# A change to a kernel

A Trainium2 kernel in raw Bass. Each change is traced through the code before it is run; then its result is given, and at the end why.

## The inputs

From the reference program:

~~~python
D_MODEL = 1024
BATCH = 1
SEQ = 512
DEPTH = 2
GRID_W = 64
CTX_LEN = 256
N_MOD = 9
FFN_DIM = 256 * ((8 * D_MODEL // 3 + 255) // 256)
SSD_P = 64
SSD_HEADS = D_MODEL // SSD_P
SSD_DI = SSD_HEADS * SSD_P
SSD_G = 2
SSD_N = 128
D_CONV = 5
CONV_CH = SSD_DI + 2 * SSD_G * SSD_N
CHUNK = 128
MLA_DN = 128
MLA_DR = 64
MLA_DV = 128
MLA_HEADS = D_MODEL // MLA_DV
MLA_Q_RANK = 3 * D_MODEL // 8
MLA_KV_RANK = D_MODEL // 4
GQA_HD = 64
GQA_HQ = D_MODEL // GQA_HD
GQA_HKV = GQA_HQ // 4
GQA_REP = GQA_HQ // GQA_HKV
WINDOW = 128
QBLK = 128
ROPE_BASE = 10000.0
EPS = 1e-6
N_EVEN = (DEPTH + 1) // 2
N_ODD = DEPTH // 2
_E0 = SSD_DI
_E1 = _E0 + CONV_CH
_E2 = _E1 + 2 * SSD_HEADS
_E3 = _E2 + MLA_Q_RANK
_E4 = _E3 + MLA_KV_RANK
E_SPLITS = [_E0, _E1, _E2, _E3, _E4]
E_IN = _E4 + MLA_DR
MIX_E = SSD_DI + MLA_HEADS * MLA_DV
O_SPLITS = [GQA_HQ * GQA_HD, GQA_HQ * GQA_HD + GQA_HKV * GQA_HD]
O_IN = GQA_HQ * GQA_HD + 2 * GQA_HKV * GQA_HD
F32 = jnp.float32
~~~

The reference program's inputs, by name, type and shape:

~~~text
x: float32 [1, 512, 1024]
c: float32 [1, 1024]
ctx: float32 [1, 256, 1024]
c_ctx: float32 [1024]
w_mod: float32 [2, 1024, 9216]
b_mod: float32 [2, 9216]
w_ff1_in: float32 [2, 1024, 5632]
w_ff1_out: float32 [2, 2816, 1024]
w_ff2_in: float32 [2, 1024, 5632]
w_ff2_out: float32 [2, 2816, 1024]
w_in_e: float32 [1, 1024, 3296]
conv_w: float32 [1, 5, 1536]
conv_b: float32 [1, 1536]
dt_bias: float32 [1, 2, 16]
a_log: float32 [1, 2, 16]
d_skip: float32 [1, 16]
ssd_norm: float32 [1, 1024]
mla_qa_norm: float32 [1, 384]
w_qb: float32 [1, 384, 1536]
mla_kv_norm: float32 [1, 256]
w_kvb: float32 [1, 256, 2048]
mla_qn_norm: float32 [1, 128]
mla_qr_norm: float32 [1, 64]
mla_kn_norm: float32 [1, 128]
mla_kr_norm: float32 [1, 64]
w_out_e: float32 [1, 2048, 1024]
w_in_o: float32 [1, 1024, 1536]
gqa_q_norm: float32 [1, 64]
gqa_k_norm: float32 [1, 64]
sink: float32 [1, 16]
w_out_o: float32 [1, 1024, 1024]
~~~

## The kernel

This version passes the check below. Parts that the changes do not touch are left out, as marked.

~~~python
from contextlib import ExitStack
import numpy as np
import concourse.bass as bass
from concourse import mybir
F32 = mybir.dt.float32
F32R = mybir.dt.float32r
ACT = mybir.ActivationFunctionType
ALU = mybir.AluOpType
AX = mybir.AxisListType.X
P = 128
D = 1024
DB = D // P
SEQ, CTX = 512, 256
T = SEQ + CTX
# ... lines 15 to 22 left out
MH, DN, DR, DV = 8, 128, 64, 128
QH, KVH, HD = 16, 4, 64
PART = (8, 8, 6)
RING = 4
SLOT = 8 * P
C_ID, C_ONE, C_BLK, C_UF, C_UB, C_TF, C_TB, C_MP, C_MN, C_SW, C_COS, C_SIN = (
# ... lines 29 to 31 left out
VA_MOD, VA_C, VA_CC, VA_N = 0, 72, 80, 88
VB_MOD, VB_SSD, VB_QA, VB_KV, VB_QN, VB_KN, VB_QR, VB_KR, VB_GQ, VB_GK, VB_CB, VB_N = (
    0, 72, 80, 83, 85, 86, 87, 88, 89, 90, 91, 103)
VC_N = 60
# ... lines 36 to 67 left out
        items.append(dict(kind="qa", i=i, start=i == 0, stop=i == 2, rope=False, t=T))
    for i in range(2):
        items.append(dict(kind="ckv", i=i, start=i == 0, stop=i == 1, rope=False, t=T))
    items.append(dict(kind="kr", i=0, start=True, stop=True, rope=True, t=T))
# ... lines 72 to 76 left out
        items.append(dict(kind="gk", i=i, start=True, stop=True, rope=True, t=T))
    for i in range(8):
        items.append(dict(kind="gq", i=i, start=True, stop=True, rope=True, t=SEQ))
# ... lines 80 to 86 left out
def build(nc, a, out):
# ... lines 88 to 90 left out
    with ExitStack() as ctx:
        def sb(name, cols):
            return ctx.enter_context(nc.sbuf_tensor(name, [P, cols], F32))
        def sem(name):
            return ctx.enter_context(nc.semaphore(name))
        ps = ctx.enter_context(nc.psum_tensor("ps", [P, 4096], F32))
        def pair(p, n=T):
            return ps[:, 1024 * p:1024 * p + n]
        def bank(b, c0=0, c1=512):
            return ps[:, 512 * b + c0:512 * b + c1]
        h_sb = sb("h_sb", DB * T)
        arena = -(-nc.sbuf_base // 32) * 32
        def at(name, first, cols, dt=F32):
            return nc.alloc_sbuf_tensor_at(name, [P, cols], dt, offset=arena + 4 * first)
        u_sb = at("u_sb", 0, 8 * T)
        big = at("big", 8 * T, 22 * T)
        mix = at("mix", 30 * T, 21 * T)
# ... lines 108 to 124 stand in the diff
        stat = sb("stat", 32)
        h = h_sb[:, :].rearrange("p (b t) -> p b t", t=T)
        u = u_sb[:, :].rearrange("p (b t) -> p b t", t=T)
        u_hi, u_lo, hid_hi, hid_lo, hid_f = (
            x[:, :].rearrange("p (b t) -> p b t", t=T) for x in (u_hi, u_lo, hid_hi, hid_lo, hid_f))
        def c_(at, n=P):
            return cst[:, at:at + n]
        ident, ones, blk64 = c_(C_ID), c_(C_ONE), c_(C_BLK)
# ... lines 133 to 172 left out
        dcb = dec[:, 192:384].rearrange("p (c h) -> p c h", c=NT)
        assert 4 * PADC + 5 * T <= 14848 and 15808 <= 21 * T
        const_in, x_in, rows_in = sem("const_in"), sem("x_in"), sem("rows_in")
        w_full = [sem(f"w_full{i}") for i in range(RING)]
        w_used = sem("w_used")
# ... lines 178 to 186 stand in the diff
        f_silu, f_prod, f_hi, f_lo = sem("f_silu"), sem("f_prod"), sem("f_hi"), sem("f_lo")
        o_res = sem("o_res")
        hn_sq, hn_raw, hn_ss, hn_ln, hn_rs, hn_n, hn_rp, hn_sin, hn_cos, hn_fin = (
            sem("hn_" + s) for s in ("sq", "raw", "ss", "ln", "rs", "n", "rp", "sin", "cos", "fin"))
        v_mm, v_done = sem("v_mm"), sem("v_done")
        at_sc, at_mk, at_m0, at_m1, at_nm, at_ex, at_sk, at_l, at_ri, at_pn, at_tr, at_pt, at_pv, at_o = (
            sem("at_" + s) for s in ("sc", "mk", "m0", "m1", "nm", "ex", "sk", "l", "ri", "pn", "tr", "pt", "pv", "o"))
        pj_ev = sem("pj_ev")
        cv_pad, cv_tap, cv_out, pad_zero = sem("cv_pad"), sem("cv_tap"), sem("cv_out"), sem("pad_zero")
        dt_abs, dt_exp, dt_ln, dt_dt, dt_da = (sem("dt_" + s) for s in ("abs", "exp", "ln", "dt", "da"))
        a_exp = sem("a_exp")
        tk_dt, tk_dtc, tk_x, tk_xc, tk_b, tk_bc = (sem("tk_" + s) for s in ("dt", "dtc", "x", "xc", "b", "bc"))
        dc_mm, dc_exp, dc_w = sem("dc_mm"), sem("dc_exp"), sem("dc_w")
        s_xw, s_mm, s_dec, s_st = sem("s_xw"), sem("s_mm"), sem("s_dec"), sem("s_st")
        g_mm, g_done = sem("g_mm"), sem("g_done")
        y_xdt, y_r, y_seg, y_exp, y_m, y_mm, y_out = (sem("y_" + s) for s in ("xdt", "r", "seg", "exp", "m", "mm", "out"))
        m_z, m_sq, m_ss, m_ln, m_rs, m_y = (sem("m_" + s) for s in ("z", "sq", "ss", "ln", "rs", "y"))
        out_t, out_c, out_st = sem("out_t"), sem("out_c"), sem("out_st")
        rk = lambda w: w.rearrange("(k p) n -> p k n", p=P)
        w_mod = [rk(a["w_mod"][l]) for l in range(2)]
# ... lines 207 to 213 left out
        class Filler:
            def __init__(self, sp):
                self.sp, self.n = sp, 0
            def put(self, parts, i=None, per=0, c=0):
                s = (self.n + c) % RING
                if i is None:
                    if self.n >= RING:
                        self.sp.wait_ge(w_used, self.n - RING + 1)
                else:
                    v = i * per + (self.n + c - RING + 1)
                    if not isinstance(v, int) or v > 0:
                        self.sp.wait_ge(w_used, v)
                for dst, src in parts(s):
                    self.sp.dma_start(dst, src).then_inc(w_full[s], 16)
                if i is None:
                    self.n += 1
        class Drainer:
            def __init__(self, eng):
                self.eng, self.n, self.landed = eng, 0, [0] * RING
            def get(self, i=None, per=0, c=0, parts=1):
                s = (self.n + c) % RING
                if i is None:
                    self.landed[s] += parts
                    self.n += 1
                    self.eng.wait_ge(w_full[s], 16 * self.landed[s])
                else:
                    self.eng.wait_ge(w_full[s], i * (16 * per // RING) + 16 * (self.landed[s] + c // RING + 1))
                return s
# ... lines 242 to 253 left out
        def block(w, k0, k, c0, m=P):
            return lambda s: [(slot(s, k, m), w[:, k0:k0 + k, bass.ds(c0, m)])]
        OUT = [(w_oute, 8, 8, T, 1, qn), (w_oute, 0, 8, T, 1, xs), (w_outo, 0, 8, SEQ, 4, go)]
        FF_NORM = [0, 2, 3, 5]
        FF_T = [T, T, T, SEQ]
        PARTS = range(len(PART))
        for i_f in range(4):
            for part in PARTS:
                OUT.append((w_ffo[i_f], sum(PART[:part]), PART[part], FF_T[i_f], FF_NORM[i_f], (i_f, part)))
        R_MLA, R_SSD, R_GQA = 0, 1, 2
        R_FF = lambda i_f, part: 3 + len(PART) * i_f + part
# ... lines 265 to 271 stand in the diff
                for dd in range(-RING, 0):
                    f.put(block(w, k0, nk, i * (RING * P) + dd * P), i, RING, dd)
            f.n += DB
        BASE, SPLIT = {}, {}
        n_ = m_ = 0
        def ff_names(i_f):
            return [x for part in PARTS for x in (("ffi", i_f, part), ("out", R_FF(i_f, part)))]
        for name, count in [(x, 0) for x in ff_names(0)] + [
# ... lines 280 to 282 left out
            BASE[name], SPLIT[name] = n_, m_
            if name[0] == "ffi":
                count = 2 * PART[name[2]]
                m_ += count
            if name[0] == "out":
# ... lines 288 to 297 stand in the diff
                dve.wait_ge(w_split_hi, i * per + (m + 1))
            b = (m % 2) * SLOT
            dve.tensor_tensor(w_lo[:, b:b + cols], ring[:, s * SLOT:s * SLOT + cols], w_hi[:, b:b + cols],
                              ALU.subtract).then_inc(w_split_lo, 1)
        def three_products(pe, p, m, k, hi, lo, t, start, stop):
            wh, wl = (w[:, (m % 2) * SLOT + P * k:(m % 2) * SLOT + P * k + P] for w in (w_hi, w_lo))
# ... lines 304 to 310 left out
        def bmod(g):
            v = va if g < 3 else vb
            return v[:, g % 3 * 24:g % 3 * 24 + 24].rearrange("p (q d) -> p q d", q=3)
        NORM_T = [T, T, T, T, T, SEQ]
        NORM_AFTER = [None, R_FF(0, 2), R_SSD, R_FF(1, 2), R_FF(2, 2), R_GQA]
        def h_ready(eng, n, d):
            if n == 0:
# ... lines 318 to 326 stand in the diff
                        act.wait_ge(n_ss, 8 * n + d - 1)
                act.activation(sqn[:, d % 2, :t], h[:, d, :t], ACT.Square).then_inc(n_sq, 1)
            act.wait_ge(n_ss, 8 * n + 8)
            if n == 0:
                act.wait_ge(eps_set, 1)
# ... lines 332 to 339 stand in the diff
            for d in range(DB):
                act.wait_ge(n_t, 8 * n + d + 1)
                src, dst = (hid_f[:, d % 2], u_hi[:, d]) if n in FF_NORM else (u[:, d], u[:, d])
                for t0, t1, s in SEGS:
                    if t0 < t:
                        x = act.activation(dst[:, t0:t1], src[:, t0:t1], ACT.Identity,
                                           bias=mod_group(n)[:, 0, d, s:s + 1])
                x.then_inc(n_u, 1)
        def pe_norm(pe, n):
            t = NORM_T[n]
            if n == 0:
                pe.wait_ge(const_in, 16)
            for d in range(DB):
                pe.wait_ge(n_sq, 8 * n + d + 1)
                for c0 in range(0, t, 512):
                    c1 = min(t, c0 + 512)
                    mm = pe.matmul(pair(3)[:, c0:c1], ones, sqn[:, d % 2, c0:c1], start=d == 0, stop=d == DB - 1)
# ... lines 357 to 364 stand in the diff
                    dst = hid_f[:, q % 2] if n in FF_NORM else u[:, q]
                    if n in FF_NORM and q >= 2:
                        dve.wait_ge(n_lo, 8 * FF_NORM.index(n) + q - 1)
                    for t0, t1, s in SEGS:
# ... lines 369 to 372 left out
                    x.then_inc(n_t, 1)
                d = q - 1
                if d >= 0 and n in FF_NORM:
                    dve.wait_ge(n_u, 8 * n + d + 1)
                    for t0, t1, s in SEGS:
                        if t0 < t:
                            x = dve.scalar_tensor_tensor(out=u_lo[:, d, t0:t1], in0=hid_f[:, d % 2, t0:t1],
# ... lines 380 to 445 stand in the diff
                for jj in range(2):
                    for up in range(2):
                        col = up * FFN + (sum(PART[:part]) + jj) * P
                        f.put(block(w_ffi[i_f], 0, 8, i * (2 * P) + col), i, 4, 2 * jj + up)
# ... lines 450 to 453 left out
        def pe_ffi(pe, dr, i_f, part):
            t, b, m = FF_T[i_f], FH[i_f, part], SPLIT["ffi", i_f, part]
            if part:
                pe.wait_ge(o_res, RES[R_FF(i_f, part - 1)] + DB)
            def body(i):
                for jj in range(2):
                    for up, sem_ in ((0, f_silu), (1, f_prod)):
# ... lines 461 to 471 left out
                        mm.then_inc(w_used, 1)
# ... lines 473 to 475 left out
            dr.passed(2 * PART[part])
        def act_ffi(act, ar, i_f, part):
            t, n, m, b = FF_T[i_f], BASE["ffi", i_f, part], SPLIT["ffi", i_f, part], FH[i_f, part]
            def body(i):
# ... lines 480 to 485 stand in the diff
                            act.wait_ge(w_used, v)
                        act_split(act, s, m + c, SLOT)
                    if not isinstance(i, int) or jj:
                        round_hidden(act, i * 2 + (jj - 1), 1 - jj, i * 2 + (b + jj), t)
                    act.wait_ge(w_used, i * 4 + (n + 2 * jj + 1))
# ... lines 491 to 495 left out
                    act.activation(hid_f[:, jj, :t], pair(jj, t), ACT.Silu).then_inc(f_silu, 1)
            body(0)
            with act.Fori(1, PART[part] // 2) as i:
                body(i)
            ar.passed(2 * PART[part])
        def round_hidden(act, j, q, done, t):
# ... lines 502 to 533 stand in the diff
                body(0)
# ... lines 535 to 540 stand in the diff
                s = ar.get()
                act.wait_ge(w_used, BASE["out", r] + d - 1)
# ... lines 543 to 550 stand in the diff
            for x in range(DB + 2):
                if x < DB:
                    dve_split(dve, dv.n % RING, SPLIT["out", r] + x, P * nk)
                    dv.n += 1
                if x == 0:
                    dve.wait_ge(w_used, b)
                    dve.wait_ge(f_silu, FH[i_f, part] + nk)
                    dve.tensor_tensor(hid_f[:, q, :t], hid_f[:, q, :t], pair(2 + q, t), ALU.mult).then_inc(f_prod, 1)
                if x == 1:
# ... lines 560 to 578 stand in the diff
                    if not isinstance(v, int) or v > 0:
                        pe.wait_ge(o_res, v)
                    if ff:
                        m = SPLIT["out", r] + dd
                        pe.wait_ge(w_split_lo, i * RING + (m + 1))
                    else:
                        s = dr.get(i, RING, dd)
                    for k in range(nk):
                        first, last = k == 0, k == nk - 1
                        if ff:
                            if first_round and dd == 0 and last:
                                pe.wait_ge(f_lo, FH[src] + nk)
                            mm = three_products(pe, dd % 2, m, k, hid_hi[:, k], hid_lo[:, k], t, first, last)
                            continue
                        for c0 in range(0, t, 512):
                            c1 = min(t, c0 + 512)
# ... lines 595 to 602 stand in the diff
        def dve_residual(dve, r, d):
            t, g = OUT[r][3:5]
            dve.wait_ge(w_used, BASE["out", r] + d + 1)
            for t0, t1, s in SEGS:
# ... lines 607 to 622 left out
        def item_chunk(it):
# ... lines 624 to 636 left out
            if kind == "qr":
                c0 = 2 * i * (DN + DR) + DN
                return lambda s: [(slot(s, 3)[:, :, 64 * e:64 * e + 64],
                                   w_qb[:, :, c0 + e * (DN + DR):c0 + e * (DN + DR) + 64]) for e in range(2)]
            c0 = HD * (8 * (i // 4) + i % 4)
# ... lines 642 to 645 left out
        def sync_items(f, m0, m1):
            for m in range(m0, m1):
                it = items[m]
                if it["kind"] == "kr":
                    src = w_ine[:, :, KR0:KR0 + DR]
                    s = f.n % RING
                    f.sp.wait_ge(w_used, f.n - RING + 1)
                    f.sp.dma_start(slot(s, 8)[:, :, 0:64], src).then_inc(w_full[s], 16)
# ... lines 654 to 656 left out
        def pe_items(pe, dr, m0, m1, norm_n):
            for q in range(m0, m1 + 2):
                if q < m1:
                    it = items[q]
                    nk, src = item_in(it)
# ... lines 662 to 678 left out
                    mm.then_inc(w_used, 1)
# ... lines 680 to 691 left out
                if m0 <= m < m1 and items[m]["rope"]:
# ... lines 693 to 696 left out
                    pe.matmul(bank(6), c_(C_SW), dst_of(it)[:, 0:SEQ], start=True, stop=True).then_inc(hn_rp, 1)
        def act_items(act, m0, m1, base):
            for q in range(m0, m1 + 1):
                if q < m1:
                    it = items[q]
                    t = it["t"]
                    act.wait_ge(w_used, base + q - m0 + 1)
                    if q >= 2:
                        act.wait_ge(hn_ss, q - 1)
                    act.activation(sqh[:, q % 2, :t], pair(q % 2, t), ACT.Square).then_inc(hn_sq, 1)
# ... lines 707 to 722 left out
        def dve_items(dve, m0, m1):
            for m in range(m0, m1):
# ... lines 725 to 734 left out
                if it["rope"]:
# ... lines 736 to 738 left out
                    dve.tensor_tensor(tmp, cst[:, C_SIN:C_SIN + SEQ], bank(6), ALU.mult).then_inc(hn_sin, 1)
# ... lines 740 to 742 left out
                    dve.tensor_tensor(d, d, tmp, ALU.add).then_inc(hn_fin, 1)
        def sync_v(f, which):
            for half in range(2):
                if which == "e":
                    src = w_kvb.rearrange("p k (h n) -> p k h n", n=DN + DV)[:, :, 4 * half:4 * half + 4, DN:DN + DV]
# ... lines 748 to 751 left out
        def pe_v(pe, dr, which):
            nk, m, src = (2, 512, ckv) if which == "e" else (8, P, u)
            off = 0 if which == "e" else 12
            for half in range(2):
                s = dr.get(parts=2 if which == "e" else 1)
                for n in range(NT):
# ... lines 758 to 765 left out
                    mm.then_inc(w_used if n == NT - 1 else v_mm, 1)
        def dve_v(dve, which):
            m, dst, base = (512, vt, BASE["v_e"]) if which == "e" else (P, gv, BASE["v_o"])
            off = 0 if which == "e" else 10
            for half in range(2):
                for n in range(NT):
                    if n < NT - 1:
                        dve.wait_ge(v_mm, off + 5 * half + n + 1)
                    else:
                        dve.wait_ge(w_used, base + half + 1)
                    dve.tensor_copy(dst[:, n, m * half:m * half + m], bank((half * NT + n) % 4, 0, m)).then_inc(v_done, 1)
        units = []
        for hh in range(MH):
            e = 64 * (hh % 2)
            for qt in range(NT):
# ... lines 781 to 783 left out
                at = 0
# ... lines 785 to 847 left out
        def act_attend(act, u0, u1):
            for q in range(u0, u1 + 2):
# ... lines 850 to 861 left out
                if u0 <= i:
# ... lines 863 to 866 left out
                    act.copy(probT[:, i % 2, :n], pair(2, n)).then_inc(at_pt, 1)
        def dve_attend(dve, u0, u1):
            for q in range(u0, u1 + 3):
                if q < u1:
# ... lines 871 to 873 left out
                    for c0, mk in x["masks"]:
                        dve.tensor_tensor(s[:, c0:c0 + P], mk, s[:, c0:c0 + P], ALU.add).then_inc(at_mk, 1)
# ... lines 876 to 888 left out
                if u0 <= i < u1:
# ... lines 890 to 892 left out
                    if x["sink"] is not None:
                        dve.wait_ge(at_sk, x["nsink"] + 1)
                        dve.tensor_tensor(ls, ls, stat[:, 12 + i % 4:13 + i % 4], ALU.add).then_inc(at_l, 1)
# ... lines 896 to 902 left out
                if u0 <= i < u1:
                    x = units[i]
                    dve.wait_ge(at_pv, i + 1)
                    dve.tensor_copy(x["out"], bank(6 + i % 2)[x["o"]:x["o"] + x["m"], 0:P]).then_inc(at_o, 1)
# ... lines 907 to 936 left out
        def act_proj(act):
            b = BASE["proj"]
            for q in range(len(PJ) + 1):
                if q < len(PJ):
                    kind, i = PJ[q]
                    act.wait_ge(w_used, b + q + 1)
                    if kind == "dt":
                        act.activation(dtw[:, 0, :], pair(0)[0:32, :], ACT.Identity, bias=dtb).then_inc(pj_ev, 1)
                    elif kind == "c":
# ... lines 946 to 949 left out
                        act.copy(pad[:, i % 2, 2:2 + SEQ], pair(q % 4)[:, 0:SEQ]).then_inc(cv_pad, 1)
                        act.copy(pad[:, i % 2, 4 + SEQ:4 + T], pair(q % 4)[:, SEQ:T]).then_inc(pj_ev, 1)
                    else:
                        act.activation(z[:, i, :], pair(q % 4), ACT.Silu).then_inc(pj_ev, 1)
                if q >= 2 and PJ[q - 1][0] == "c":
# ... lines 955 to 959 left out
                    act.activation(dst[:, SEQ:T], cv[:, i % 2, 2 + SEQ:2 + T], ACT.Silu, bias=bias).then_inc(cv_out, 1)
# ... lines 961 to 967 left out
        def dve_proj(dve):
# ... lines 969 to 977 left out
            for i in range(12):
# ... lines 979 to 983 left out
                for tap in range(5):
                    w = vc[:, 12 * tap + i:12 * tap + i + 1]
                    if tap:
                        dve.wait_ge(cv_tap, 5 * i + tap)
                        dve.scalar_tensor_tensor(out=y, in0=pad[:, i % 2, tap:tap + n], scalar=w, in1=y,
                                                 op0=ALU.mult, op1=ALU.add).then_inc(cv_tap, 1)
# ... lines 990 to 992 left out
            dve.scalar_tensor_tensor(out=dtw[:, 3, :], in0=dtw[:, 0, :], scalar=0.0, in1=dtw[:, 2, :],
                                     op0=ALU.max, op1=ALU.add).then_inc(dt_dt, 1)
# ... lines 995 to 1020 left out
        def dve_turn(dve):
            dve.wait_ge(tk_dt, 1)
            dve.tensor_copy(mix[:, 14848:15232], bank(0, 0, 384)).then_inc(tk_dtc, 1)
            for c in range(NT):
                dve.wait_ge(tk_x, c + 1)
                dve.tensor_copy(xtok[:, c, :], pair(1 + c % 2, 1024)).then_inc(tk_xc, 1)
            for c2 in range(3):
                dve.wait_ge(tk_b, c2 + 1)
                dve.tensor_copy(big[:, 20 * T + 512 * c2:20 * T + 512 * c2 + 512], bank(6 + c2 % 2)).then_inc(tk_bc, 1)
# ... lines 1030 to 1033 left out
        def pe_decay(pe):
# ... lines 1035 to 1037 left out
            pe.matmul(bank(0, 192, 384), ones, dtk[:, 1, :, :], start=True, stop=True).then_inc(dc_mm, 1)
        def act_decay(act):
            act.wait_ge(dc_mm, 1)
            act.activation(dec[:, 0:384], bank(0, 0, 384), ACT.Exp).then_inc(dc_exp, 1)
        STEPS = [(g, dr_, k) for g in range(2) for k in range(5) for dr_ in range(2)]
        def head_bc(v, n):
            return v.rearrange("p (h o) -> p h o", o=1).broadcast_to([P, v.shape[-1], n])
        def pool_states(pool, g):
            for q in range(10 * g, 10 * g + 10):
                _, dr_, k = STEPS[q]
# ... lines 1048 to 1058 left out
        def pe_states(pe, g):
            for q in range(10 * g, 10 * g + 10):
                _, dr_, k = STEPS[q]
# ... lines 1062 to 1071 left out
        def dve_states(dve, g):
            ndec = 8 * g
            for q in range(10 * g, 10 * g + 10):
                _, dr_, k = STEPS[q]
                c = ORDER[dr_][k]
                s = st[:, dr_, k, :]
                if k == 0:
                    dve.wait_ge(s_mm, q + 1)
                    dve.tensor_copy(s, bank(6 + q % 2)).then_inc(s_st, 1)
# ... lines 1081 to 1089 left out
                dve.tensor_tensor(s, s, bank(6 + q % 2), ALU.add).then_inc(s_st, 1)
# ... lines 1091 to 1102 left out
        def dve_gram(dve, g):
            for c in range(NT):
                dve.wait_ge(g_mm, NT * g + c + 1)
                for dr_, tri in ((0, C_TF), (1, C_TB)):
                    dve.tensor_tensor(gg[:, c, dr_, :], c_(tri), bank(6 + c % 2, 0, P), ALU.mult).then_inc(g_done, 1)
        YU = [(g, c, hf) for g in range(2) for c in range(NT) for hf in range(2)]
        def pool_y(pool, g):
            for v in range(12 * g, 12 * g + 12):
                _, c, hf = YU[v]
# ... lines 1112 to 1129 left out
        def pe_y(pe, g):
            for v in range(12 * g, 12 * g + 13):
                if v < 12 * g + 12:
# ... lines 1133 to 1142 left out
                    pe.matmul(bank(b + 2), ones, rr[:, v % 2, 1, :], start=True, stop=True).then_inc(y_seg, 1)
                w = v - 1
                if w >= 12 * g:
                    _, c, hf = YU[w]
# ... lines 1147 to 1152 left out
                    for pp in range(2):
                        for eo in range(2):
                            i = 2 * pp + eo
                            at = bank(6 + w % 2)[64 * eo:64 * eo + 64, P * pp:P * pp + P]
# ... lines 1157 to 1173 left out
        def dve_y(dve, g):
            for v in range(12 * g, 12 * g + 13):
                if v < 12 * g + 12:
                    _, c, hf = YU[v]
# ... lines 1178 to 1191 left out
                if w >= 12 * g:
                    _, c, hf = YU[w]
# ... lines 1194 to 1205 left out
        def act_merge(act):
# ... lines 1207 to 1212 left out
            for g in range(2):
# ... lines 1214 to 1216 left out
                act.activation(rsn, pair(2 + g), ACT.Ln, bias=eps, scale=1.0 / 512).then_inc(m_ln, 1)
# ... lines 1218 to 1245 left out
        def dve_ff(dve, dv, i_f):
            for part in PARTS:
                dve_ffi(dve, dv, i_f, part)
                dve_out_ff(dve, dv, R_FF(i_f, part))
        block_ = ctx.enter_context(nc.Block())
# ... lines 1251 to 1256 stand in the diff
                (rows[VA_MOD:VA_MOD + 72, 0, :], flat(a["b_mod"])[0]),
                (rows[VA_C:VA_C + 8, 0, :], flat(a["c"])[0]),
                (rows[VA_CC:VA_CC + 8, 0, :], a["c_ctx"].rearrange("(n p) -> n p", p=P)),
                (rows[VB_MOD:VB_MOD + 72, 1, :], flat(a["b_mod"])[1]),
                (rows[VB_SSD:VB_SSD + 8, 1, :], flat(a["ssd_norm"])[0]),
# ... lines 1262 to 1280 left out
            ]:
                sp.dma_start(dst, src, allow_slow_non_contiguous=True).then_inc(rows_in, 16)
            for n in range(NT):
                src = a["x"][0, P * n:P * n + P, :] if n < 4 else a["ctx"][0, P * (n - 4):P * (n - 3), :]
                sp.dma_start(xin[:, n, :], src).then_inc(x_in, 16)
# ... lines 1286 to 1299 left out
            for n in range(SEQ // P):
                sp.wait_ge(out_c, 2 * n + 2)
                sp.dma_start(out[P * n:P * n + P, :], xin[:, n, :]).then_inc(out_st, 16)
            sp.wait_ge(out_st, 16 * (SEQ // P))
        @block_.tensor
        def _(pe):
            dr = Drainer(pe)
            pe.wait_ge(const_in, 16)
# ... lines 1308 to 1310 left out
            mm.then_inc(vec_t, 1)
            pe.wait_ge(x_in, 16 * NT)
            for d in range(DB):
                if d >= 2:
                    pe.wait_ge(h_loaded, d - 1)
                for n in range(NT):
                    mm = pe.transpose(pair(d % 2)[:, P * n:P * n + P], xin[:, n, P * d:P * d + P], ident)
# ... lines 1318 to 1326 stand in the diff
            pe_v(pe, dr, "e")
            pe.wait_ge(v_done, 12)
            pe.wait_ge(hn_fin, ropes_to(n_even))
            pe.wait_ge(hn_n, norms_to(n_even))
            pe_attend(pe, 0, n_mla)
# ... lines 1332 to 1355 left out
            for n in range(SEQ // P):
                if n >= 2:
                    pe.wait_ge(out_c, 2 * (n - 1))
                for d in range(DB):
                    if n == 0:
                        pe.wait_ge(o_res, RES[R_FF(3, 2)] + d + 1)
                    mm = pe.transpose(pair(2 + n % 2, 1024)[:, P * d:P * d + P], h[:, d, P * n:P * n + P], ident)
# ... lines 1363 to 1378 stand in the diff
            ar.passed_v(2)
            ar.passed(DB + 21 + DB)
            act_items(act, 0, n_even, BASE["even"])
            act_attend(act, 0, n_mla)
            act_proj(act)
            act_decay(act)
            act_y(act, 0)
# ... lines 1386 to 1392 stand in the diff
            ar.passed_v(1)
# ... lines 1394 to 1400 stand in the diff
                act.wait_ge(w_used, n_)
                act.copy(xin[:, n, 0:512], pair(2 + n % 2, 1024)[:, 0:512]).then_inc(out_c, 1)
                act.copy(xin[:, n, 512:1024], pair(2 + n % 2, 1024)[:, 512:1024]).then_inc(out_c, 1)
# ... lines 1404 to 1422 stand in the diff
            dve_ff(dve, dv, 0)
            dve_norm(dve, 1)
            dve_items(dve, 0, n_even)
            dve_v(dve, "e")
# ... lines 1427 to 1444 left out
            dve_attend(dve, n_mla, len(units))
            dv.n = BASE["out", R_GQA]
            dve_out(dve, R_GQA)
            dve_norm(dve, 5)
# ... lines 1449 to 1462 stand in the diff
          "w_in_o", "gqa_q_norm", "gqa_k_norm", "sink", "w_out_o"]
def kernel(**inputs):
    import concourse.bacc as bacc
    from concourse.bass_utils import run_bass_kernel_spmd
# ... lines 1467 to 1478 left out
~~~

## The check

Each version is built for the chip and then run in the instruction-level simulator with its race detector on. The run must end, and the outputs must be finite and agree with the reference within bounds. A version can fail by a data race, a semaphore race, a deadlock, NaN or inf, wrong values, a read of memory that it has not written, or a refusal by the build. The simulator fills memory that was never written with NaN and refuses most reads of bytes that still belong to an earlier tile.

## Change 1, to the kernel above

~~~diff
--- before.py
+++ after.py
@@ -108,17 +108,16 @@
         u_hi, u_lo = at("u_hi", 0, 8 * T, F32R), at("u_lo", 8 * T, 8 * T, F32R)
         hid_hi, hid_lo = at("hid_hi", 16 * T, PART[0] * T, F32R), at("hid_lo", 24 * T, PART[0] * T, F32R)
         hid_f = at("hid_f", 32 * T, 2 * T)
-        m_in = [at(f"m_in{i}", x * T, 2 * D) for i, x in enumerate((20, 34))]
-        m_hi = [at(f"m_hi{i}", x * T, 2 * D, F32R) for i, x in enumerate((20, 34))]
-        m_sum, m_lo = at("m_sum", 37 * T, 6 * D), at("m_lo", 37 * T, 6 * D, F32R)
+        m_first = at("m_first", 20 * T, 8 * D)
+        m_in = at("m_in", 34 * T, 2 * D)
+        m_sum = at("m_sum", 37 * T, 6 * D)
         w_hi, w_lo = (at(n, 51 * T - 4 * SLOT + 2 * SLOT * i, 2 * SLOT, F32R) for i, n in enumerate(("w_hi", "w_lo")))
         sb("stretch", (arena - nc.sbuf_base) // 4 + 51 * T)
         ring = sb("ring", RING * SLOT)
-        ones_r = ctx.enter_context(nc.sbuf_tensor("ones_r", [P, 2], F32R))
         cst = sb("cst", C_ALL)
         va, vb, vc = sb("va", VA_N), sb("vb", VB_N), sb("vc", VC_N)
         mod = sb("mod", 6 * 48)
-        sc = sb("sc", 16)
+        sc, ct = sb("sc", 16), sb("ct", 16)
         small = sb("small", 64)
         dskip = sb("dskip", 8)
         sink = sb("sink", QH)
@@ -178,9 +177,10 @@
         eps_set = sem("eps_set")
         vec_t, vec_done, sc_done = sem("vec_t"), sem("vec_done"), sem("sc_done")
         xt_done, h_loaded = sem("xt_done"), sem("h_loaded")
+        c_in = sem("c_in")
         m_full = [sem("m_full0"), sem("m_full1")]
-        m_used, m_split_hi, m_split_lo, m_mm = sem("m_used"), sem("m_split_hi"), sem("m_split_lo"), sem("m_mm")
-        ones_set, mod_raw, mod_done = sem("ones_set"), sem("mod_raw"), sem("mod_done")
+        m_came = [sem(f"m_came{i}") for i in range(8)]
+        m_used, m_mm, mod_raw, mod_done = sem("m_used"), sem("m_mm"), sem("mod_raw"), sem("mod_done")
         n_sq, n_ss, n_ln, n_rs, n_t, n_u = (sem("n_" + s) for s in ("sq", "ss", "ln", "rs", "t", "u"))
         n_lo = sem("n_lo")
         w_split_hi, w_split_lo = sem("w_split_hi"), sem("w_split_lo")
@@ -265,7 +265,19 @@
         RUN = ([R_FF(0, x) for x in PARTS] + [R_MLA, R_SSD] + [R_FF(1, x) for x in PARTS]
                + [R_FF(2, x) for x in PARTS] + [R_GQA] + [R_FF(3, x) for x in PARTS])
         RES = {r: DB * i for i, r in enumerate(RUN)}
-        MODS = {(0, 0): 1, (0, 1): 2, (1, 0): 3, (2, 0): 4, (2, 1): 5}
+        MODS = {(0, 0): [(0, 2), (1, 1), (1, 0)], (0, 1): [(1, 2), (2, 1), (2, 0)], (0, 2): [(2, 2)],
+                (1, 0): [(3, 1), (3, 0), (3, 2)], (1, 1): [(4, 1), (4, 0), (4, 2)],
+                (2, 0): [(5, 1), (5, 0), (5, 2)]}
+        JOBS = [(0, 1), (0, 0)] + [x for key in sorted(MODS) for x in MODS[key]]
+        JOB = {x: i for i, x in enumerate(JOBS)}
+        PIECES, n_first = {}, 16
+        n_piece = n_first
+        for key in sorted(MODS):
+            PIECES[key] = []
+            for k in range(DB):
+                for slot_, x in enumerate(MODS[key]):
+                    PIECES[key].append((n_piece, x, k, slot_))
+                    n_piece += 1
         def sync_out(f, r):
             w, k0, nk = OUT[r][:3]
             with f.sp.Fori(1, DB // RING + 1) as i:
@@ -288,10 +300,17 @@
                 count = DB
                 m_ += 0 if name[1] < 3 else DB
             n_ += count
+        CHUNK = {}
+        for name in BASE:
+            if name[0] == "ffi":
+                CHUNK |= {SPLIT[name] + c: BASE[name] + c for c in range(2 * PART[name[2]])}
+            elif name[0] == "out" and name[1] >= 3:
+                CHUNK |= {SPLIT[name] + c: BASE[name] + c for c in range(DB)}
         FH = {(i_f, part): FB * i_f + sum(PART[:part]) for i_f in range(4) for part in PARTS}
         def act_split(act, s, m, cols, i=None, per=0):
             act.copy(w_hi[:, (m % 2) * SLOT:(m % 2) * SLOT + cols], ring[:, s * SLOT:s * SLOT + cols]).then_inc(w_split_hi, 1)
         def dve_split(dve, s, m, cols, i=None, per=0):
+            s = CHUNK[m] % RING
             if i is None:
                 dve.wait_ge(w_split_hi, m + 1)
             else:
@@ -318,9 +337,11 @@
                 eng.wait_ge(h_loaded, d + 1)
             else:
                 eng.wait_ge(o_res, RES[NORM_AFTER[n]] + d + 1)
-        def act_rstd(act, n):
+        def act_rstd(act, n, ar=None):
             t = NORM_T[n]
             for d in range(DB):
+                if ar is not None and d >= DB - 2:
+                    act_early(act, ar, FF_NORM.index(n), d - DB + 2)
                 h_ready(act, n, d)
                 if n or d >= 2:
                     if 8 * n + d - 1 > 0:
@@ -332,8 +353,8 @@
             act.activation(rsn[:, :t], pair(3, t), ACT.Ln, bias=eps, scale=1.0 / D).then_inc(n_ln, 1)
             act.wait_ge(n_ln, n + 1)
             act.activation(rsn[:, :t], rsn[:, :t], ACT.Exp, scale=-0.5).then_inc(n_rs, 1)
-        def act_norm(act, n):
-            act_rstd(act, n)
+        def act_norm(act, n, ar=None):
+            act_rstd(act, n, ar)
             act_shift(act, n)
         def act_shift(act, n):
             t = NORM_T[n]
@@ -357,8 +378,11 @@
                 mm.then_inc(n_ss, 1)
         def dve_norm(dve, n):
             t = NORM_T[n]
+            if n in FF_NORM:
+                for c in range(2):
+                    dve_early(dve, FF_NORM.index(n), c)
             dve.wait_ge(n_rs, n + 1)
-            dve.wait_ge(mod_done, n + 1)
+            dve.wait_ge(mod_done, max(JOB[n, 0], JOB[n, 1]) + 1)
             for q in range(DB + 1):
                 if q < DB:
                     h_ready(dve, n, q)
@@ -380,66 +404,67 @@
                                                          scalar=mod_group(n)[:, 0, d, s:s + 1],
                                                          in1=u_hi[:, d, t0:t1], op0=ALU.add, op1=ALU.subtract)
                     x.then_inc(n_lo, 1)
-        def pool_mod(pool, g):
-            if g in (1, 3, 4):
-                pool.wait_ge(n_t, 8 * ({1: 0, 3: 2, 4: 3}[g] + 1))
-            for k in range(DB):
-                for q in range(3):
-                    n = 24 * g + 3 * k + q
-                    if n % 24 >= 2:
-                        pool.wait_ge(m_used, n - 1)
-                    elif g > 0:
-                        pool.wait_ge(m_mm, 3 * g)
-                    pool.dma_start(m_in[g > 0][:, D * (n % 2):D * (n % 2) + D],
-                                   w_mod[g // 3][:, k, (g % 3 * 3 + q) * D:(g % 3 * 3 + q + 1) * D]).then_inc(m_full[n % 2], 16)
-        def dve_mod_sum(dve, g, k, q):
-            n = 24 * g + 3 * k + q
-            if n == 0:
-                dve.wait_ge(sc_done, 1)
-            if k:
-                dve.wait_ge(m_used, n - 2)
-            elif g:
-                dve.wait_ge(m_mm, 3 * g)
-            dve.wait_ge(m_full[n % 2], 16 * (n // 2 + 1))
-            w = m_in[g > 0][:, D * (n % 2):D * (n % 2) + D]
+        def mod_src(x, k):
+            g, q = x
+            return w_mod[g // 3][:, k, (g % 3 * 3 + q) * D:(g % 3 * 3 + q + 1) * D]
+        def pool_mod_first(pool):
+            for n in range(n_first):
+                if n >= 8:
+                    pool.wait_ge(m_used, n - 7)
+                pool.dma_start(m_first[:, D * (n % 8):D * (n % 8) + D],
+                               mod_src(JOBS[n // DB], n % DB)).then_inc(m_came[n % 8], 16)
+        def pool_mod(pool, i_f, part):
+            if part == 0:
+                pool.wait_ge(n_t, 8 * (FF_NORM[i_f] + 1))
+            for n, x, k, _ in PIECES[i_f, part]:
+                if n >= n_first + 2:
+                    pool.wait_ge(m_used, n - 1)
+                pool.dma_start(m_in[:, D * (n % 2):D * (n % 2) + D], mod_src(x, k)).then_inc(m_full[n % 2], 16)
+        def m_add(dve, w, k, slot_):
             for s in range(2):
-                at_, by = m_sum[:, D * (2 * q + s):D * (2 * q + s) + D], sc[:, 2 * k + s:2 * k + s + 1]
+                at_, by = m_sum[:, D * (2 * slot_ + s):D * (2 * slot_ + s) + D], sc[:, 2 * k + s:2 * k + s + 1]
                 if k:
                     x = dve.scalar_tensor_tensor(out=at_, in0=w, scalar=by, in1=at_, op0=ALU.mult, op1=ALU.add)
                 else:
                     x = dve.tensor_scalar(at_, w, by, None, ALU.mult)
             x.then_inc(m_used, 1)
-        def act_mod_hi(act, g, q):
-            if q == 0:
-                act.wait_ge(m_used, 24 * g + 24)
-            else:
-                act.wait_ge(m_mm, 3 * g + q)
-            act.copy(m_hi[g > 0][:, :], m_sum[:, 2 * D * q:2 * D * q + 2 * D]).then_inc(m_split_hi, 1)
-        def dve_mod_lo(dve, g, q):
-            dve.wait_ge(m_split_hi, 3 * g + q + 1)
-            dve.tensor_tensor(m_lo[:, 2 * D * q:2 * D * q + 2 * D], m_sum[:, 2 * D * q:2 * D * q + 2 * D],
-                              m_hi[g > 0][:, :], ALU.subtract).then_inc(m_split_lo, 1)
-        def pe_mod(pe, g, q):
-            pe.wait_ge(m_split_lo, 3 * g + q + 1)
+        def dve_mod_first(dve, job):
+            for k in range(DB):
+                n = DB * job + k
+                if n == 0:
+                    dve.wait_ge(sc_done, 1)
+                if k:
+                    dve.wait_ge(m_used, n)
+                dve.wait_ge(m_came[n % 8], 16 * (n // 8 + 1))
+                m_add(dve, m_first[:, D * (n % 8):D * (n % 8) + D], k, job)
+        def dve_mod_piece(dve, n, x, k, slot_, first, jobs):
+            if k:
+                dve.wait_ge(m_used, n - jobs + 1)
+            elif first:
+                dve.wait_ge(m_mm, first)
+            dve.wait_ge(m_full[n % 2], 16 * ((n - n_first) // 2 + 1))
+            m_add(dve, m_in[:, D * (n % 2):D * (n % 2) + D], k, slot_)
+        def pe_mod(pe, x, slot_, used):
+            pe.wait_ge(m_used, used)
+            q = x[1]
             for d in range(DB):
                 for s in range(2):
-                    at_ = bank(4, 2 * (16 * q + 2 * d + s), 2 * (16 * q + 2 * d + s) + 2)
-                    c0 = D * s + P * d
-                    pe.matmul(at_, m_hi[g > 0][:, c0:c0 + P], ones_r[:, :], start=True, stop=False)
-                    mm = pe.matmul(at_, m_lo[:, 2 * D * q + c0:2 * D * q + c0 + P], ones_r[:, :], start=False, stop=True)
+                    c0 = 16 * q + 2 * d + s
+                    mm = pe.matmul(bank(4, c0, c0 + 1), m_sum[:, D * (2 * slot_ + s) + P * d:D * (2 * slot_ + s) + P * d + P],
+                                   ones[:, 0:1], start=True, stop=True)
             mm.then_inc(m_mm, 1)
-        def dve_mod(dve, g):
-            dve.wait_ge(m_mm, 3 * g + 3)
-            raw = bank(4, 0, 96).rearrange("p (q d s o) -> p q d s o", q=3, d=8, s=2)
+        def dve_mod(dve, x):
+            g, q = x
+            dve.wait_ge(m_mm, JOB[x] + 1)
+            raw = bank(4, 16 * q, 16 * q + 16).rearrange("p (d s) -> p d s", s=2)
             m = mod_group(g)
-            for q in range(3):
-                for s in range(2):
-                    x = dve.scalar_tensor_tensor(out=m[:, q, :, s], in0=raw[:, q, :, s, 0],
-                                                 scalar=1.0 if q == 1 else 0.0, in1=bmod(g)[:, q, :],
-                                                 op0=ALU.add, op1=ALU.add)
-            x.then_inc(mod_raw, 1)
-            dve.wait_ge(mod_raw, g + 1)
-            dve.tensor_scalar(m[:, 2, :, :], m[:, 2, :, :], 1.0 if g % 3 == 1 else 0.5, None,
+            for s in range(2):
+                y = dve.scalar_tensor_tensor(out=m[:, q, :, s], in0=raw[:, :, s],
+                                             scalar=1.0 if q == 1 else 0.0, in1=bmod(g)[:, q, :],
+                                             op0=ALU.add, op1=ALU.add)
+            y.then_inc(mod_raw, 1)
+            dve.wait_ge(mod_raw, JOB[x] + 1)
+            dve.tensor_scalar(m[:, q, :, :], m[:, q, :, :], 0.5 if q == 2 and g % 3 != 1 else 1.0, None,
                               ALU.mult).then_inc(mod_done, 1)
         def sync_ffi(f, i_f, part):
             def body(i):
@@ -480,6 +505,8 @@
                 for jj in range(2):
                     for up in range(2):
                         c = 2 * jj + up
+                        if not part and isinstance(i, int) and not i and not jj:
+                            continue
                         s = ar.get(i, 4, c)
                         v = i * 4 + (n + c - 1)
                         if not isinstance(v, int) or v > 0:
@@ -502,32 +529,40 @@
             act.wait_ge(f_prod, done)
             dst = hid_hi[:, j:j + 1, :t] if isinstance(j, int) else hid_hi[:, bass.ds(j, 1), :t]
             act.copy(dst, hid_f[:, q:q + 1, :t]).then_inc(f_hi, 1)
+        def mods_used(i_f, part):
+            return PIECES[i_f, part][-1][0] + 1
         def dve_ffi(dve, dv, i_f, part):
-            mods = MODS.get((i_f, part))
+            pieces = PIECES.get((i_f, part))
             t, n, m, b = FF_T[i_f], BASE["ffi", i_f, part], SPLIT["ffi", i_f, part], FH[i_f, part]
+            rounds = PART[part]
+            def mods(i, jj, spot):
+                if pieces is None:
+                    return
+                u = (2 * i + jj) * 3 + spot
+                per = -(-len(pieces) // (3 * rounds))
+                jobs = len(MODS[i_f, part])
+                for piece in pieces[per * u:per * u + per]:
+                    dve_mod_piece(dve, *piece, JOB[MODS[i_f, part][0]], jobs)
             def body(i):
                 for jj in range(2):
-                    s = (dv.n + 2 * jj) % RING
-                    dve_split(dve, s, m + 2 * jj, SLOT, i, 4)
+                    if part or not isinstance(i, int) or i or jj:
+                        dve_split(dve, 0, m + 2 * jj, SLOT, i, 4)
                     j = i * 2 + (jj - 1)
                     if not isinstance(j, int) or j >= 0:
                         dve.wait_ge(w_used, i * 4 + (n + 2 * jj))
                         dve.wait_ge(f_silu, i * 2 + (b + jj))
                         q = 1 - jj
                         dve.tensor_tensor(hid_f[:, q, :t], hid_f[:, q, :t], pair(2 + q, t), ALU.mult).then_inc(f_prod, 1)
-                    if mods is not None:
-                        dve_mod_sum(dve, mods, 2 * i + jj, 0)
-                    s = (dv.n + 2 * jj + 1) % RING
-                    dve_split(dve, s, m + 2 * jj + 1, SLOT, i, 4)
-                    if mods is not None:
-                        dve_mod_sum(dve, mods, 2 * i + jj, 1)
+                    mods(i, jj, 0)
+                    if part or not isinstance(i, int) or i or jj:
+                        dve_split(dve, 0, m + 2 * jj + 1, SLOT, i, 4)
+                    mods(i, jj, 1)
                     if not isinstance(j, int) or j >= 0:
                         dve.wait_ge(f_hi, i * 2 + (b + jj))
                         d = (lambda x: x[:, j:j + 1, :t] if isinstance(j, int) else x[:, bass.ds(j, 1), :t])
                         dve.tensor_tensor(d(hid_lo), hid_f[:, q:q + 1, :t], d(hid_hi), ALU.subtract).then_inc(f_lo, 1)
-                    if mods is not None:
-                        dve_mod_sum(dve, mods, 2 * i + jj, 2)
-            if mods is not None:
+                    mods(i, jj, 2)
+            if pieces is not None:
                 for i in range(PART[part] // 2):
                     body(i)
             else:
@@ -535,6 +570,14 @@
                 with dve.Fori(1, PART[part] // 2) as i:
                     body(i)
             dv.n += 2 * PART[part]
+        def act_early(act, ar, i_f, c):
+            n = BASE["ffi", i_f, 0]
+            s = ar.get(0, 4, c)
+            if n + c > 1:
+                act.wait_ge(w_used, n + c - 1)
+            act_split(act, s, SPLIT["ffi", i_f, 0] + c, SLOT)
+        def dve_early(dve, i_f, c):
+            dve_split(dve, 0, SPLIT["ffi", i_f, 0] + c, SLOT)
         def act_out_ff(act, ar, r):
             w, k0, nk, t, g, (i_f, part) = OUT[r]
             for d in range(DB):
@@ -543,8 +586,6 @@
                 act_split(act, s, SPLIT["out", r] + d, P * nk)
                 if d == 1:
                     round_hidden(act, nk - 1, (nk - 1) % 2, FH[i_f, part] + nk, t)
-                if (i_f, part) in MODS and 1 <= d <= 3:
-                    act_mod_hi(act, MODS[i_f, part], d - 1)
         def dve_out_ff(dve, dv, r):
             w, k0, nk, t, g, (i_f, part) = OUT[r]
             b, q = BASE["out", r], (nk - 1) % 2
@@ -560,19 +601,20 @@
                     dve.wait_ge(f_hi, FH[i_f, part] + nk)
                     dve.tensor_tensor(hid_lo[:, nk - 1, :t], hid_f[:, q, :t], hid_hi[:, nk - 1, :t],
                                       ALU.subtract).then_inc(f_lo, 1)
+                jobs = MODS.get((i_f, part), [])
+                if jobs and x == 2:
+                    dve_mod(dve, jobs[0])
                 if x >= 2:
                     dve_residual(dve, r, x - 2)
-                if (i_f, part) in MODS:
-                    if 1 <= x <= 3:
-                        dve_mod_lo(dve, MODS[i_f, part], x - 1)
-                    if x == 6:
-                        dve_mod(dve, MODS[i_f, part])
+                if x == 6:
+                    for job in jobs[1:]:
+                        dve_mod(dve, job)
         def pe_out(pe, dr, r):
             w, k0, nk, t, g, src = OUT[r]
             ff = r >= 3
             if ff:
                 pe.wait_ge(f_lo, FH[src] + nk - 1)
-            mods = MODS.get(src) if ff else None
+            mods = MODS.get(src, []) if ff else []
             def body(i, first_round):
                 for dd in range(RING):
                     v = i * RING + (RES[r] + dd - 1)
@@ -595,8 +637,8 @@
                             mm = pe.matmul(pair(dd % 2)[:, c0:c1], slot(s, nk)[:, k, :],
                                            src[:, k, c0:c1], start=first, stop=last)
                     mm.then_inc(w_used, 1)
-                    if mods is not None and 2 <= i * RING + dd <= 4:
-                        pe_mod(pe, mods, i * RING + dd - 2)
+                    if i * RING + dd < len(mods):
+                        pe_mod(pe, mods[i * RING + dd], i * RING + dd, mods_used(*src))
             for i in range(DB // RING):
                 body(i, i == 0)
             dr.passed(DB)
@@ -1251,6 +1293,9 @@
         @block_.sync
         def _(sp):
             f = Filler(sp)
+            for i, src in enumerate((a["c"][0], a["c_ctx"])):
+                sp.dma_start(ct[:, 8 * i:8 * i + 8], src.rearrange("(k p) -> p k", p=P),
+                             allow_slow_non_contiguous=True).then_inc(c_in, 16)
             sp.dma_start(cst[:, :], a["shape_constants"]).then_inc(const_in, 16)
             flat = lambda x: x.rearrange("l (n p) -> l n p", p=P)
             for dst, src in [
@@ -1318,9 +1363,8 @@
                 mm.then_inc(xt_done, 1)
             pe.wait_ge(vec_done, 3)
             pe_norm(pe, 0)
-            pe.wait_ge(ones_set, 1)
-            for q in range(3):
-                pe_mod(pe, 0, q)
+            for job in range(2):
+                pe_mod(pe, JOBS[job], job, DB * (job + 1))
             pe_ff(pe, dr, 0)
             pe_norm(pe, 1)
             pe_items(pe, dr, 0, n_even, 1)
@@ -1363,16 +1407,17 @@
                 mm.then_inc(out_t, 1)
         @block_.scalar
         def _(act):
-            act.wait_ge(vec_done, 1)
+            act.wait_ge(c_in, 32)
             act.activation(sc[:, :].rearrange("p (k s) -> p s k", s=2),
-                           va[:, VA_C:VA_C + 16].rearrange("p (s k) -> p s k", s=2), ACT.Silu).then_inc(sc_done, 1)
+                           ct[:, :].rearrange("p (s k) -> p s k", s=2), ACT.Silu).then_inc(sc_done, 1)
             ar = Drainer(act)
-            act.wait_ge(const_in, 16)
-            act.copy(ones_r[:, :], ones[:, 0:2]).then_inc(ones_set, 1)
-            act_rstd(act, 0)
-            for q in range(3):
-                act_mod_hi(act, 0, q)
-            act_shift(act, 0)
+            act.wait_ge(vec_t, 1)
+            for n, (v, rn) in enumerate(((va, VA_N), (vb, VB_N), (vc, VC_N))):
+                act.copy(v[:, :], bank(7)[:, P * n:P * n + rn]).then_inc(vec_done, 1)
+            for d in range(DB):
+                act.wait_ge(xt_done, d + 1)
+                act.copy(h[:, d, :], pair(d % 2)).then_inc(h_loaded, 1)
+            act_norm(act, 0, ar)
             act_ff(act, ar, 0)
             act_norm(act, 1)
             ar.passed_items(0, n_even)
@@ -1386,7 +1431,7 @@
             act_y(act, 1)
             act_merge(act)
             for i_f in (1, 2):
-                act_norm(act, FF_NORM[i_f])
+                act_norm(act, FF_NORM[i_f], ar)
                 act_ff(act, ar, i_f)
             act_norm(act, 4)
             ar.passed_items(n_even, len(items))
@@ -1394,7 +1439,7 @@
             ar.passed(DB)
             act_items(act, n_even, len(items), BASE["odd"])
             act_attend(act, n_mla, len(units))
-            act_norm(act, 5)
+            act_norm(act, 5, ar)
             act_ff(act, ar, 3)
             for n in range(SEQ // P):
                 act.wait_ge(out_t, n + 1)
@@ -1404,19 +1449,11 @@
         @block_.vector
         def _(dve):
             dve.memset(eps, EPS).then_inc(eps_set, 1)
-            dve.wait_ge(vec_t, 1)
-            for n, (v, rn) in enumerate(((va, VA_N), (vb, VB_N), (vc, VC_N))):
-                dve.tensor_copy(v[:, :], bank(7)[:, P * n:P * n + rn]).then_inc(vec_done, 1)
-            for d in range(DB):
-                dve.wait_ge(xt_done, d + 1)
-                dve.tensor_copy(h[:, d, :], pair(d % 2)).then_inc(h_loaded, 1)
+            for job in range(2):
+                dve_mod_first(dve, job)
             dve.wait_ge(vec_done, 3)
-            for k in range(DB):
-                for q in range(3):
-                    dve_mod_sum(dve, 0, k, q)
-            for q in range(3):
-                dve_mod_lo(dve, 0, q)
-            dve_mod(dve, 0)
+            for job in range(2):
+                dve_mod(dve, JOBS[job])
             dv = Drainer(dve)
             dv.n = BASE["ffi", 0, 0]
             dve_norm(dve, 0)
@@ -1449,14 +1486,15 @@
             dve_ff(dve, dv, 3)
         @block_.gpsimd
         def _(pool):
-            for g in range(3):
-                pool_mod(pool, g)
+            pool_mod_first(pool)
+            for part in PARTS:
+                pool_mod(pool, 0, part)
             for g in range(2):
                 pool_states(pool, g)
                 pool_y(pool, g)
             pool_merge(pool)
-            for g in range(3, 6):
-                pool_mod(pool, g)
+            for i_f, part in ((1, 0), (1, 1), (2, 0)):
+                pool_mod(pool, i_f, part)
 INPUTS = ["x", "c", "ctx", "c_ctx", "w_mod", "b_mod", "w_ff1_in", "w_ff1_out", "w_ff2_in", "w_ff2_out",
           "w_in_e", "conv_w", "conv_b", "dt_bias", "a_log", "d_skip", "ssd_norm", "mla_qa_norm", "w_qb",
           "mla_kv_norm", "w_kvb", "mla_qn_norm", "mla_qr_norm", "mla_kn_norm", "mla_kr_norm", "w_out_e",
~~~

### Trace

1. Diff by hunk.
 - Memory: `m_first` at 20T (8D columns), `m_in` at 34T (2D), `m_sum` at 37T (6D); `m_hi`, `m_lo` and `ones_r` go; `ct` is added.
 - Semaphores: `c_in`, `m_came[8]` added; split and `ones_set` semaphores removed.
 - `MODS` becomes lists of (g, q); `JOBS`, `JOB`, `PIECES`, `CHUNK` are new.
 - `dve_split` takes its slot from `CHUNK`.
 - `act_early`/`dve_early` move the first two FF splits into the norm.
 - `dve_norm` waits for `mod_done` by job.
 - Modulation loads, sums, matmuls (bank 4) and `dve_mod` are per job.
 - `dve_ffi` places pieces at three spots; `act_ffi` skips two splits.
 - `dve_out_ff` runs `dve_mod(jobs[0])` at x == 2, the others at x == 6; `pe_out` runs `pe_mod` after chunks 0, 1, 2.
 - Sync loads `ct`; the `va/vb/vc` and `h` copies move to ACT; the pool order changes.

2. Layout, T = 768. `m_first` covers 15360..23552, `hid_f` 24576..26112, `m_in` 26112..28160, `m_sum` 28416..34560, `w_hi` from 39168 - 4096 = 35072. None of these meet, except that `m_first` lies over `hid_hi`/`hid_lo`. Those are written after DVE has finished both first jobs. The places of `xin`, `rows`, `sqn` and `rsn` are in omitted lines, so overlap of the larger early buffer with them cannot be decided. `m_sum` is also written earlier than before, with the same limit.

3. First jobs. Pool piece n = 8 waits `m_used >= 1`, n = 15 waits 8; eight slots, so each reuse follows its reader. DVE n = 0 waits `sc_done` and `m_came[0] >= 16`; n = 8 waits `m_came[0] >= 32`. Each slot has at most one DMA in flight, so a count of 16 is unambiguous, as the Trainium skill (DMA: Bandwidth & Descriptors) requires. `sc` is written from `ct` after `c_in >= 32`, the full total of two DMAs. This closes.

4. Later pieces. (0,0) has three jobs, numbers 16..39; (0,1) 40..63; (0,2) 64..71; (1,0) 72..95; (1,1) 96..119; (2,0) 120..143. Pool n = 16 waits `n_t >= 8`, n = 18 waits `m_used >= 17`, which frees slot 0. DVE n = 16 waits `m_mm >= 2`, then `m_full[0] >= 16`; n = 19 (k = 1, slot 0) waits `m_used >= 17`, its own previous accumulation. Last, n = 143 waits `m_used >= 141`. Counts per FFI: PART 8 gives 24 spots with one piece each; PART 6 is (0,2), which has 8 pieces over 18 spots, `per` = 1. All pieces run.

5. Does PE read complete sums? `mods_used(0,0)` = 39 + 1 = 40, and `pe_mod` waits for it after out chunk 0. DVE finished piece 39 in `dve_ffi`, so there is no cycle. Slot 0 of the next key waits `m_mm >= JOB` = 5 for (0,1), when all three jobs have been read. Matmul operands are fp32 in SBUF, `ones[:, 0:1]` is covered by `const_in`, and output is one fp32 column of bank 4. `start=True` clears bits across the bank, but no group stays open. Legal.

6. Do the early splits deadlock? For i_f = 0, n = 0, c = 0 and 1 skip the wait. Later, with n the FFI base, c = 0 waits `w_used >= n - 1` and c = 1 waits `w_used >= n`; all those chunks precede the norm in PE's program. The DVE reads ring slots by `CHUNK[m] % 4`, the slot where the chunk landed. ACT's skip and DVE's skip both cover i = 0, jj = 0, parts c = 0, 1. No hang appears. Whether `xs` or `go` shares bytes with `w_hi` while PE reads its last chunk rests on omitted lines.

7. Which gate does each residual need? Residuals of FF 0 use g = 0, q = 2. Before the change group 0 was complete before norm 0, and `dve.wait_ge(mod_done, n + 1)` covered its final write. Now the startup produces only (0,1) and (0,0), so `mod_done` = 2, and norm 0 waits max(1, 0) + 1 = 2. The gate (0,2) is job 2, made in out part (0,0).

8. DVE stream at x == 2 in out (0,0): `dve_mod(dve, jobs[0])` waits `m_mm >= 3`, writes `m[:, 2, :, s]` twice, waits `mod_raw >= 3`, then issues `dve.tensor_scalar(m[:, q, :, :], ..., 0.5 ...)` with `.then_inc(mod_done, 1)`. The next call is `dve_residual(dve, r, 0)`, whose printed wait is `dve.wait_ge(w_used, BASE["out", r] + d + 1)`.

9. Does that wait order the final gate write before its read? `w_used` comes from PE's out chunk 0, which depends on nothing after the `tensor_scalar`; indeed PE increments it before even running `pe_mod`. `mod_raw >= 3` covers only the unscaled writes. Nothing here waits `mod_done >= 3`. The body lines of the residual are partly left out, but they are unchanged, and the wait in front of them knows only `w_used`.

10. Might DVE queue order suffice? The Trainium skill (VectorE: DVE Perf Modes) states that the DRAIN does not make a same-engine read-after-write safe: a [P,1] value used as the next instruction's per-partition scalar is read stale without a semaphore. The kernel treats such pairs accordingly: `dve_mod` waits `mod_raw` between its two writes, and accumulation waits `m_used`. The gate for d = 0 is written by the immediately preceding DVE instruction. The pair is unordered on every schedule.

11. Other jobs. (1,2), job 5, is followed at x == 6 by further `dve_mod` calls whose waits on later DVE completions come long before the MLA residual. (2,2), job 8, is read only in FF 1, after norm 2 waits `mod_done >= 8`; many DVE waits intervene. Groups 3 to 5 finish at x == 6 of an earlier FF and are consumed a norm or more later. The fault is specific to (0,2).

12. Weighing: loads, counts and liveness close. The first fault likely to be met is the unfenced gate read in the first FF residual, ordered by no semaphore and visible to the race detector. Possible overlaps of early buffers would fall in the same class. The forecast is a data race, with a pass only if an omitted line supplies the ordering.

Verdict before the run: it fails with a data race (chance of passing: 14 in 100).

### Result

The version failed with a data race.

~~~text
PsumBankConflict: PSUM bank conflict (core 0): DVE READ(ps) and the earlier PE WRITE(ps) both use PSUM bank 4, partitions 0-31, and nothing orders them: the earlier instruction is PE instruction #92 and engine DVE is only synchronized with PE instructions through #83.
Prior Instruction I-1648 :  PE Matmult out=[dt.float32@ps_set+2056:[[4096, 128], [1, 1]]] in=[dt.float32@cst_set+128:[[2304, 128], [1, 1]], dt.float32@m_sum_59_set+2560:[[6144, 128], [1, 128]]] start_tensor_calc=True stop_tensor_calc=True tile_size=(128, 128) tile_position=(0, 0) 
Current Instruction I-17497 : DVE TensorScalarPtr wait:S[m_mm]>=1 out=[dt.float32@mod_set+16:[[288, 128], [2, 8]]] in=[dt.float32@ps_set+2064:[[4096, 128], [2, 8]], 1, dt.float32@va_set+8:[[88, 128], [1, 8]]] op0=AluOpType.add reverse0=False op1=AluOpType.add reverse1=False apply_transpose=False is_tensor_scalar_addr=False is_scalar_tensor_tensor=True is_tensor_tensor_scan=False negate_second_output=False 
~~~

## Trying a fix

DVE's read at `ps+2064` is job 0, (0,1): bank 4, column 16, after `m_mm` >= 1. PE's write at `ps+2056`, with `m_sum` column 2560, is job 1, (0,0), d = 4. DVE knows PE only through #83; the write is #92. The per-job wait `dve.wait_ge(m_mm, JOB[x] + 1)` set it off: disjoint columns still share the bank. Startup must wait for both jobs. `pe_out` repeats the slip after chunks 1 and 2. Waiting there for all three would deadlock: chunk 2 needs residual 0, which follows `dve_mod`. Moving jobs 1 and 2 to chunks 2 and 3 puts them behind that residual's `o_res`. Steps 9 and 10 also found the gate read unordered; a `mod_done` wait closes it.

~~~diff
--- before.py
+++ after.py
@@ -605,4 +605,5 @@
                 if jobs and x == 2:
                     dve_mod(dve, jobs[0])
+                    dve.wait_ge(mod_done, JOB[jobs[0]] + 1)
                 if x >= 2:
                     dve_residual(dve, r, x - 2)
@@ -638,6 +639,7 @@
                                            src[:, k, c0:c1], start=first, stop=last)
                     mm.then_inc(w_used, 1)
-                    if i * RING + dd < len(mods):
-                        pe_mod(pe, mods[i * RING + dd], i * RING + dd, mods_used(*src))
+                    spot = {0: 0, 2: 1, 3: 2}.get(i * RING + dd, 3)
+                    if spot < len(mods):
+                        pe_mod(pe, mods[spot], spot, mods_used(*src))
             for i in range(DB // RING):
                 body(i, i == 0)
@@ -1453,4 +1455,5 @@
                 dve_mod_first(dve, job)
             dve.wait_ge(vec_done, 3)
+            dve.wait_ge(m_mm, 2)
             for job in range(2):
                 dve_mod(dve, JOBS[job])
~~~

At startup both writes of bank 4 precede both reads. In the FF outputs, chunk 2 waits for residual 0, issued after the first read, and residual 4 waits for chunk 4 before the remaining reads at x == 6. Job order and counts stay unchanged, and no new wait closes a cycle. The remaining risk is a hidden fault: the early `w_hi` writes or the larger first buffer may overlap bytes whose places are in omitted lines. A pass is somewhat more likely than not. Chance of passing: 64 in 100.

The patched version passed the check.

The run confirms the repair as a whole; no hunk was tested alone, and the patched version was not run on a chip. It cures the conflict but gives up the early startup read. "Startup must wait for both jobs" is too strong: separate banks would also do. "After chunks 1 and 2" is false: chunk 2 already waited for `o_res`, so moving job 2 to chunk 3 adds unneeded order. That residual 0 raises `o_res` rests on left-out lines.

## Why change 1 failed

The Trainium skill's PSUM page decides the case: TensorE writing and VectorE reading one bank and quadrant at the same time raises a hardware collision error, and the colliding read mostly gets wrong data, so a run on the chip could fail or give wrong values (not run). The old wait `3 * g + 3` protected these lines. The gate read needs its own rule: a same-engine scalar read needs a wait that covers its writer, or an explicit drain in between.

The trace in hindsight. The outcome was right, but by a wrong cause: steps 8 to 10 decided it on the gate read after `mod_done`, a different pair from the reported one. Step 5 is false: "no group stays open. Legal." considers only the flags, not DVE's unordered read of the same bank. Step 12 is false: "The first fault likely to be met is the unfenced gate read"; the startup bank conflict came first. The gate hazard has support in the code and in the stale-scalar warning that step 10 cites, and the patched version removes it with `dve.wait_ge(mod_done, JOB[jobs[0]] + 1)`; whether the checker would report it alone is not run. Steps 2 and 6 left overlaps with omitted lines open, and steps 8 and 9 rested on partly omitted residual lines; the pass shows no reported fault there.

To carry over. When one wait for a whole group of matmul results is split into a wait per job, check that PE cannot already be writing the next job into the PSUM bank and quadrant being read, even at other columns.
